# A change to a kernel

A Trainium2 kernel in raw Bass. Each change is traced through the code before it is run; then its result is given, and at the end why.

## The inputs

From the reference program:

~~~python
D_MODEL = 1024
BATCH = 1
SEQ = 256
DEPTH = 1
DEC_BATCH = 8
DEC_SEQ = 1
PAST_LEN = 2048
PAGE_SIZE = 128
N_BRANCH = 4
BR_WIDTH = D_MODEL // 2
N_GROUPS = 4
GROUP_CH = BR_WIDTH // N_GROUPS
CHUNK = 128
CONV_B_WIDTH = 3
POOL_WINDOWS = (2, 4, 8, 16)
POOL_STATE = max(POOL_WINDOWS) - 1
CONF_WIDTH = 31
N_EXPERTS = 64
TOP_K = 8
N_EXPERT_GROUPS = 8
TOPK_GROUPS = 4
D_EXPERT = D_MODEL // 4
D_SHARED = D_EXPERT
ROUTED_SCALE = 2.5
EPS = 1e-6
A_COLS = 2 * BR_WIDTH
B_COLS = 3 * BR_WIDTH
C_COLS = BR_WIDTH
D_COLS = 2 * BR_WIDTH
G_COLS = N_BRANCH * D_MODEL
IN_COLS = A_COLS + B_COLS + C_COLS + D_COLS + G_COLS
IN_SPLITS = (A_COLS, A_COLS + B_COLS, A_COLS + B_COLS + C_COLS, A_COLS + B_COLS + C_COLS + D_COLS)
kernel_name = "hybrid_gated_conv_pool_chunkmlp_moe_decoder_step"
~~~

The reference program's inputs, by name, type and shape:

~~~text
x_prompt: float32 [1, 256, 1024]
x_sample: float32 [8, 1, 1024]
state_conv: float32 [1, 8, 2, 512]
state_pool: float32 [1, 8, 15, 512]
state_conf: float32 [1, 8, 30, 512]
c_prompt: float32 [1, 1024]
c_sample: float32 [8, 1024]
ada_w: float32 [1, 1024, 6144]
ada_b: float32 [1, 6144]
norm1_g: float32 [1, 1024]
norm2_g: float32 [1, 1024]
w_in: float32 [1, 1024, 8192]
sgu_ln_g: float32 [1, 512]
sgu_ln_b: float32 [1, 512]
sgu_w: float32 [1, 4, 128, 128]
sgu_b: float32 [1, 4, 128]
conv_w: float32 [1, 3, 512]
pool_w: float32 [1, 4, 128, 128]
pool_scale: float32 [1, 512]
conf_w: float32 [1, 31, 512]
conf_b: float32 [1, 512]
conf_ln_g: float32 [1, 512]
conf_ln_b: float32 [1, 512]
w_branch: float32 [1, 4, 512, 1024]
w_out: float32 [1, 1024, 1024]
router_w: float32 [1, 1024, 64]
router_bias: float32 [1, 64]
e_gate: float32 [1, 64, 1024, 256]
e_up: float32 [1, 64, 1024, 256]
e_down: float32 [1, 64, 256, 1024]
s_gate: float32 [1, 1024, 256]
s_up: float32 [1, 1024, 256]
s_down: float32 [1, 256, 1024]
final_g: float32 [1024]
~~~

## The kernel

This version passes the check below. Parts that the changes do not touch are left out, as marked.

~~~python
from contextlib import ExitStack
import numpy as np
import concourse.bass as bass
from concourse import mybir
F32 = mybir.dt.float32
F32R = mybir.dt.float32r
I32 = mybir.dt.int32
BF16 = mybir.dt.bfloat16
ALU = mybir.AluOpType
ACT = mybir.ActivationFunctionType
AX = mybir.AxisListType
P = 128
D = 1024
KT = D // P
BR = D // 2
CT = BR // P
SEQ = 256
NS = 8
TOK = SEQ + NS
TILES = [(0, P), (P, P), (2 * P, NS)]
NC_ROWS = NS + 1
# ... lines 22 to 28 left out
BLK = 512
UNIT = BLK // 2
ADA_TILE = 32
# ... lines 32 to 39 stand in the diff
          + [("out", 0), ("out", 1)])
SPLIT = [(kind, j, h) for kind, j in BLOCKS for h in range(2)]
SPLIT_AT = {u: i for i, u in enumerate(SPLIT)}
# ... lines 43 to 47 left out
MIX_ORDER = (2, 0, 1)
FINAL_ORDER = (2, 0, 1)
# ... lines 50 to 57 stand in the diff
            if j == 7:
                out += ["wsT"] + [("hist", n) for n in range(4)] + [("vt", t) for t in range(3)]
# ... lines 60 to 68 left out
        elif kind == "win":
            k, half = (j - 8) // 2, (j - 8) % 2
# ... lines 71 to 90 left out
def bank_of(name):
    return (JOB[name] + FIRST_BANK) % NBANK, JOB[name] // NBANK
# ... lines 93 to 128 left out
SAMPLE_TILE = 32
# ... lines 130 to 132 left out
def bass_decoder_step(nc, x_prompt, x_sample, state_conv, state_pool, state_conf, c_prompt, c_sample,
# ... lines 134 to 139 left out
    with ExitStack() as ctx:
        def sb(name, shape, dt=F32):
            return ctx.enter_context(nc.sbuf_tensor(name, shape, dt))
# ... lines 143 to 150 left out
        def sem(name):
            return ctx.enter_context(nc.semaphore(name))
        psum = ctx.enter_context(nc.psum_tensor("psum", [P, NBANK, 512], F32))
        wexp = sb_twin("wexp", [P, UNROLL, SLOTF])
        rooms = wexp[:, 2:4, :].rearrange("p a n -> p (a n)")
        ring_room = rooms.rearrange("p (s n) -> p s n", s=RING + 2)
        early = wexp[:, 0:2, :].rearrange("p a n -> p (a n)")
# ... lines 158 to 176 left out
        xn = sb_twin("xn", [P, 3, D])
        hT = sb_twin("hT", [P, KT, TOK])
        mod_room = sb_twin("mod_room", [P, 4 * D])
        mod = mod_room[0:NC_ROWS, :]
        bc = sb("bc", [P, 4, D])
        mT = sb_twin("mT", [P, KT, TOK])
        mid = sb_twin("mid", [P, 5 * D + 64])
        AT_V = CT * TOK
        AT_LN, AT_SGU = AT_V + 3 * BR, AT_V + 5 * BR
        dcv = mid[:, 0:CT * TOK].rearrange("p (c t) -> p c t", c=CT)
        v_sb = mid[:, AT_V:AT_LN].rearrange("p (t c) -> p t c", t=3)
# ... lines 188 to 202 stand in the diff
        ident = sb("ident", [P, P])
        lower = sb("lower", [P, P])
# ... lines 205 to 218 left out
        rank_of_job = sb("rank_of_job", [P, NE])
        key_bias = sb("key_bias", [P, NE])
# ... lines 221 to 226 stand in the diff
        epsc = sb("epsc", [P, 1])
        sqrt_first = sb("sqrt_first", [P, 1])
# ... lines 229 to 240 left out
        gcol = sb("gcol", [P, UNROLL, 1])
        token_of = sb("token_of", [P, 2])
# ... lines 243 to 248 stand in the diff
        y_rows = mT[:, :, :].rearrange("p k t -> p (k t)")[:, 0:2 * D].rearrange("p (b d) -> p b d", b=2)
        xg = [xn[:, 0, :], xn[:, 1, :], xn[:, 2, :], bc[:, 2, :]]
        used[0] = 0
        def in_mid(n):
# ... lines 253 to 255 left out
            return mid[:, at:at + n]
# ... lines 257 to 284 left out
        sh_actT = bc[:, 0, 0:2 * TOK].rearrange("p (j t) -> p j t", j=2)
        sh_part = mod_room[:, 2 * D:2 * D + BLK]
# ... lines 287 to 289 left out
        fing = bc[:, 1, :]
        oh = bc[:, 1, 0:6 * P].rearrange("p (b t c) -> p b t c", b=2, t=3)
# ... lines 292 to 298 stand in the diff
                   lst_ready xt_done dma_may_go scatter_row_ready ys_act ys_dve x2_ready
                   ld_fin x_idx x_gat x_y x_sc scattered st_stored c_silu
                   x_norm h_split v_ready ws_ready ld_param pooled_ready g2_rows dconv_ready sq_ready
                   y_split m_split sel_ready h_raw oh_ready list_done shared_taken act_ready
# ... lines 303 to 309 stand in the diff
        gu_full = [sem(f"gu_full{s}") for s in range(UNROLL)]
        down_full = [sem(f"down_full{s}") for s in range(UNROLL)]
        def col(c, r, n=P):
            return prm[0:n, c, r:r + 1]
        def await_full(eng, name):
            b, before = bank_of(name)
            eng.wait_ge(bank_full[b], before + 1)
            return psum[:, b, :]
        def free(ins, name):
            return ins.then_inc(bank_free[bank_of(name)[0]], 1)
        def await_freed(eng, name):
            b, before = bank_of(name)
            eng.wait_ge(bank_free[b], before + 1)
        def rows_of(i, t, n, a, b):
            return mod[0:n, i * D + a:i * D + b] if t == 2 else bc[0:n, i, a:b]
# ... lines 325 to 327 left out
        def unit_source(kind, j, h):
            if kind == "br":
                return w_branch[0, j, :, h * BLK:(h + 1) * BLK].rearrange("(k p) n -> p k n", p=P)
            w = {"win": w_in, "out": w_out}[kind]
# ... lines 332 to 338 stand in the diff
            view = unit_view(u)
            n = view.shape[2] // 2
            return view[:, :, q * n:(q + 1) * n]
        def high_room(u):
            c = SPLIT_AT[u]
            spare = c - len(SPLIT) + 4
            return spare_hi[spare] if spare in (0, 1) else ring_room[:, RING + c % 2, :]
# ... lines 346 to 348 left out
        def await_unit(eng, u):
            i = SPLIT_AT[u]
            eng.wait_ge(ring_full[i % RING], 16 * (i // RING + 1))
# ... lines 352 to 394 left out
        def _(sp):
            sp.dma_start(crow[0:NS], c_sample).then_inc(S["ld_c"], 16)
            sp.dma_start(crow[NS:NC_ROWS], c_prompt).then_inc(S["ld_c"], 16)
            def load(dst, src, name):
                sp.dma_start(dst, src).then_inc(S[name], 16)
            def load_ada(j):
# ... lines 401 to 407 stand in the diff
                load(hist[0:NS * HP, 1, :], state_pool[0].rearrange("s h c -> (s h) c"), "ld_stage")
                for a in range(2):
                    load(hist[0:4 * HF, 2 + a, :], state_conf[0, 4 * a:4 * a + 4].rearrange("s h c -> (s h) c"), "ld_stage")
                load(lnv[:, 0, :], sgu_ln_g.to_broadcast([P, BR]), "ld_param")
                load(lnv[:, 1, :], sgu_ln_b.to_broadcast([P, BR]), "ld_param")
                load(sgub, sgu_b[0:1].rearrange("a g q -> a (g q)").to_broadcast([P, BR]).rearrange("p (g q) -> p g q", g=CT), "ld_param")
                with nc.allow_non_contiguous_dma(reason="one weight per group"):
                    load(w00[:], sgu_w[0, :, 0, 0:1].rearrange("g a -> a g").to_broadcast([NS, CT]), "ld_param")
                load(poolw, pool_w[0].rearrange("g c d -> c g d"), "ld_param")
# ... lines 417 to 427 stand in the diff
                if i == RING - 1:
                    load_parameters()
                n, at = divmod(i - FIRST_BRANCH, PER_BRANCH)
                if i >= FIRST_BRANCH:
                    if (n, at) == (0, 3):
                        await_freed(sp, ("pw", CT - 1))
# ... lines 434 to 436 left out
                    if 0 < n < 4 and at == 2:
                        await_full(sp, ("ada", 3 + 2 * n))
                        load_ada(4 + 2 * n)
                    if n < 4 and at == 5:
                        await_full(sp, ("ada", 4 + 2 * n))
                        load_ada(5 + 2 * n)
            await_full(sp, ("ada", 11))
# ... lines 444 to 446 left out
            for table in (y_even, y_odd):
                for t0, p, a in ((0, P, 2), (SEQ, NS, 1)):
                    sp.dma_start(table[t0:t0 + p * a].rearrange("(p a) (b c) -> p (a b) c", p=p, c=P),
                                 zeros[0:p, :].unsqueeze(1).to_broadcast([p, a * KT, P])).then_inc(S["tables_zero"], 16)
# ... lines 451 to 469 left out
            await_freed(sp, "order")
# ... lines 471 to 500 left out
            def load_added():
                sp.wait_ge(S["x_sc"], 16 * NE * (ROUNDS - 1))
                for t, (t0, n) in enumerate(TILES):
                    sp.dma_start(fin_extra[0:n, t], y_odd[t0:t0 + n]).then_inc(S["x_fin"], 16)
            sp.wait_ge(S["down_done"], 2 * NE)
            extra_passes(sp, longest_list(sp), extra, finish=load_added)
            for m, t in enumerate(FINAL_ORDER):
                t0, n = TILES[t]
# ... lines 509 to 513 left out
        def _(pool):
            n_chain = [0]
            def link(ins):
                n_chain[0] += 1
                ins.then_inc(S["pool_chain"], 1)
                pool.wait_ge(S["pool_chain"], n_chain[0])
# ... lines 520 to 548 left out
            g.iota(full_[:, :, 0], pattern=[[-1, FULL_GROUPS]], base=LARGE - 1, channel_multiplier=0)
            g.iota(full_[:, :, 2], pattern=[[1, FULL_GROUPS]], base=LARGE, channel_multiplier=0)
            g.iota(light[:, :, 1:4:2], pattern=[[2, LIGHT_GROUPS], [1, 2]], base=LARGE + FULL_GROUPS, channel_multiplier=0)
# ... lines 552 to 557 stand in the diff
            g.memset(st[:], 1.0)
            g.memset(bns[:], 1.0)
# ... lines 560 to 568 left out
            def spread(i):
                await_freed(pool, ("ada", 5 + 2 * i))
                if i == 0:
                    await_freed(pool, "wsT")
# ... lines 573 to 576 left out
                g.dma_start(h_table[i:i + 1], mod[NS:NC_ROWS, i * D:(i + 1) * D]).then_inc(S["row_out"], 16)
                pool.wait_ge(S["row_out"], 16 * (i + 1))
                need(pool, S["rows_spread"], 16 * i)
                g.dma_start(bc[:, i, :], h_table[i:i + 1, :].to_broadcast([P, D])).then_inc(S["rows_spread"], 16)
# ... lines 581 to 583 left out
            for m, t in enumerate(MIX_ORDER):
                t0, n = TILES[t]
                pool.wait_ge(S["h2_ready"], m + 1)
                g.dma_start(h_table[t0:t0 + n], xn[0:n, t, :]).then_inc(S["h2_stored"], 16)
# ... lines 588 to 591 left out
            def gather(i, j):
# ... lines 593 to 595 left out
                pool.sem_inc(S["dma_may_go"], 1)
# ... lines 597 to 600 left out
            def scatter(i, j):
# ... lines 602 to 606 left out
                pool.sem_inc(S["dma_may_go"], 1)
# ... lines 608 to 615 left out
            g.dma_start(fing, final_g.rearrange("(a d) -> a d", a=1).to_broadcast([P, D])).then_inc(S["ld_fin"], 16)
# ... lines 617 to 634 left out
            for t in FINAL_ORDER:
                t0, n = TILES[t]
                g.dma_start(fin_y[0:n, t], y_even[t0:t0 + n]).then_inc(fin_ld[t], 16)
            def extra(r, e, n):
                pool.wait_ge(S["x_idx"], n + 1)
                pool.sem_inc(S["dma_may_go"], 1)
# ... lines 641 to 644 left out
                pool.sem_inc(S["dma_may_go"], 1)
# ... lines 646 to 654 left out
        def _(pe):
            mm = nc.tensor.matmul
            def claim(name):
                b, before = bank_of(name)
                need(pe, bank_free[b], before)
                return psum[:, b, :]
            def full(ins, name):
                ins.then_inc(bank_full[bank_of(name)[0]], 1)
# ... lines 663 to 669 left out
            def mm3(out, a, b, start, stop):
                for x, y in ((0, 0), (0, 1), (1, 0)):
                    last = mm(out, a[x], b[y], start=start and x == y == 0, stop=stop and x == 1)
                return last
            def turn(out, src, rows):
                return nc.tensor.transpose(out, src, ident[0:rows, 0:rows])
            pe.wait_ge(S["consts"], 1)
            pe.wait_ge(S["c_silu"], 1)
            out = claim("cT")
# ... lines 679 to 719 stand in the diff
                    out = claim(name)
                    for k in range(KT):
                        if (j, c) == (1, 0):
                            pe.wait_ge(S["h_split"], k + 1)
                        last = mm3(out[:, 0:TOK], [x[:, k, :] for x in w], [as_r(hT_hi[:, k, :]), as_r(hT[:, k, :])],
                                   start=(k == 0), stop=(k == KT - 1))
                    full(last, name)
            def state(name, made_of, src, at, n):
                await_freed(pe, made_of)
# ... lines 729 to 732 left out
            for j in (1, 7, 6, 3, 4, 5, 2, 0):
                columns(j, [("z", j, c) for c in range(CT)])
                if j == 7:
# ... lines 736 to 746 left out
                    await_freed(pe, ("z", 1, CT - 1))
# ... lines 748 to 799 left out
            def turn_h(t):
                t0, n = TILES[t]
# ... lines 802 to 807 left out
            for t, j in MIX_JOBS:
                t0, n = TILES[t]
# ... lines 810 to 822 left out
            def logits(out, t, ks):
                t0, n = TILES[t]
# ... lines 825 to 827 left out
            for t in MIX_ORDER[:2]:
                await_freed(pe, ("h2T", t, 1))
# ... lines 830 to 834 left out
            for h in range(2):
                await_freed(pe, ("h2T", MIX_ORDER[2], h))
# ... lines 837 to 863 left out
            def order_of_experts():
                pe.wait_ge(S["sort_rank"], 1)
                out = claim("order")
                full(mm(out[:, 0:NE], expert[:, :], to_job[:, 0, :], start=True, stop=True), "order")
            def turn_for_sort():
                pe.wait_ge(S["sort_in"], 1)
# ... lines 870 to 873 left out
            def sort():
                await_freed(pe, "sort_turn")
# ... lines 876 to 901 left out
            def shared_down(m):
                t, h = divmod(m, 2)
                t0, n = TILES[t]
# ... lines 905 to 922 left out
            def up(i, j, ks):
                e = UNROLL * i + j
                x, w = xgT[j % 2], w_gu[j]
                if ks[0] == 0:
                    pe.wait_ge(S["xgt_act"], e + 1)
                    pe.wait_ge(S["xgt_dve"], e + 1)
# ... lines 929 to 942 left out
            def turn_act(i, j):
# ... lines 944 to 946 left out
                if rows_used(i, j) == QUARTER:
                    turn(psum[:, 2, 0:P], act[:, j % 2, 0:P], P).then_inc(S["tact_done"], 1)
# ... lines 949 to 952 left out
            def down(i, j):
                e = UNROLL * i + j
                a, w = actT[:, j % 2], w_dn[j]
                pe.wait_ge(S["actT_ready"], e + 1)
# ... lines 957 to 981 left out
            def last_sum(a, t, h, first=False):
                t0, n = TILES[t]
                out = psum[SAMPLE_TILE * h:SAMPLE_TILE * h + n, SAMPLE_BANK, :] if t == 2 else psum[:, LAST_BANKS[t][h], :]
                y = raw_rows if t == 2 else y_rows
                return mm(out, to_token[:, a, t0:t0 + n], y[:, a, h * BLK:(h + 1) * BLK], start=first, stop=(a == 1),
                          tile_position=(0, SAMPLE_TILE * h if t == 2 else 0))
            def sum_rows(i, t):
                t0, n = TILES[t]
# ... lines 990 to 994 left out
            def sums_of_large(i, j):
                e = UNROLL * i + j
                if j == 2:
                    pe.wait_ge(S["xgt_act"], e + 2)
                    pe.wait_ge(S["xgt_dve"], e + 2)
                    sum_rows(i, 0)
                if j == 3:
                    pe.wait_ge(S["xgt_act"], e + 2)
                    pe.wait_ge(S["xgt_dve"], e + 2)
# ... lines 1004 to 1012 left out
            def first_sums_of_large():
                rows_ready(UNROLL * LAST + 1)
                pe.wait_ge(S["to_token_ready"], SUMMED + 1)
                pe.wait_ge(S["xgt_act"], NE)
                pe.wait_ge(S["xgt_dve"], NE)
# ... lines 1018 to 1106 left out
        def _(ac):
            n_chain = [0]
            def link(ins):
                n_chain[0] += 1
                ins.then_inc(S["act_chain"], 1)
                ac.wait_ge(S["act_chain"], n_chain[0])
            def load(dst, src, name):
                ac.dma_start(dst, src).then_inc(S[name], 16)
# ... lines 1115 to 1121 stand in the diff
            load(prow[R_CONVW:R_CONVW + 3], conv_w[0], "ld_prow")
# ... lines 1123 to 1128 stand in the diff
                    last = F(xn[0:n, t, :], x_sb[0:n, t, :], ACT.Square, accum_out=st[0:n, t, 0:1])
                link(last)
                F(st[:, :, 1], st[:, :, 0], ACT.Sqrt, scale=1.0 / D, bias=epsc[:, 0:1]).then_inc(done, 1)
# ... lines 1132 to 1134 left out
            def split_until(end):
                for m in range(n_split[0], min(end, 2 * len(SPLIT))):
                    u, q = SPLIT[m // 2], m % 2
                    if q == 0:
                        await_unit(ac, u)
                    if u == ("out", 0, 0):
                        ac.wait_ge(S["dconv_ready"], 1)
# ... lines 1142 to 1148 stand in the diff
                    F(as_r(high(u, q)), low(u, q), ACT.Copy).then_inc(S["w_hi"], 1)
                n_split[0] = max(n_split[0], end)
            def while_pe_on(kind, j, h, q):
                split_until(2 * SPLIT_AT[kind, j, h] + q + AHEAD)
            def h_high(k):
# ... lines 1154 to 1168 stand in the diff
                h_high(4 * half + 3)
                split_until(2 * half + 2)
            def z_out(j, func, dst, reader):
                for c in range(CT):
                    while_pe_on("win", j, c // 2, c % 2)
                    b = await_full(ac, ("z", j, c))
                    if reader:
                        await_freed(ac, ("z", reader, c))
                    free(F(dst(c), b[:, 0:TOK], func), ("z", j, c))
            def state_rows(name, rows, h, prompt, sample):
                b = await_full(ac, name)
                free(F(rows[0:h + NS, :], b[0:h + NS, :], ACT.Copy), name)
                await_freed(ac, name)
                ac.dma_start(prompt[0, 0], rows[0:h, :]).then_inc(S["st_stored"], 16)
                ac.dma_start(sample[0, :, h - 1, :], rows[h:h + NS, :]).then_inc(S["st_stored"], 16)
            z_out(1, ACT.Gelu, lambda c: v_cols[:, c, :], None)
            z_out(7, ACT.Sigmoid, lambda c: tmpT[:, c, :], None)
            for c in range(CT):
                while_pe_on("win", 6, c // 2, c % 2)
                if c == 1:
                    ac.wait_ge(S["v_mean"], 1)
                    F(st[:, :, 6], st[:, :, 5], ACT.Sqrt, bias=epsc[:, 0:1]).then_inc(S["v_std"], 1)
# ... lines 1191 to 1196 left out
            ac.dma_start(chunk_v_s[0, :, 0, :], v_sb[0:NS, 2, :]).then_inc(S["v_stored"], 16)
# ... lines 1198 to 1202 left out
            def split_y(n, k):
                if n == 0:
                    await_freed(ac, ("pw", CT - 1))
                else:
                    await_full(ac, ("pr", BR_ORDER[n - 1], KT - 1))
                if k == 1:
                    await_freed(ac, ("z", 2, CT - 1))
                elif k != 2:
                    ac.wait_ge(S["ya_ready" if k == 0 else "yd_ready"], CT)
                F(as_r(y_hi), ybr[:, k], ACT.Copy).then_inc(S["y_hi_ready"], 1)
            def merged_high(q):
                ac.wait_ge(S["mrg_ready"], q + 1)
                F(as_r(m_hi[:, 2 * q:2 * q + 2, :]), mT[:, 2 * q:2 * q + 2, :], ACT.Copy).then_inc(S["m_hi_ready"], 1)
            for n, k in enumerate(BR_ORDER):
                if n < 3:
                    split_y(n, k)
                else:
                    await_freed(ac, "cmean")
                    F(tmpT[:, :, :], dcv[:, :, :], ACT.Square).then_inc(S["sq_ready"], 1)
                for d in range(KT):
                    while_pe_on("win", 8 + 2 * k + d // 4, d // 2 % 2, d % 2)
                    b = await_full(ac, ("zg", k, d))
                    if n:
                        await_freed(ac, ("pr", BR_ORDER[n - 1], d))
# ... lines 1227 to 1230 left out
                    if n == 3 and d == 3:
                        ac.wait_ge(S["dn_ready"], 1)
                        for c in range(CT):
                            F(ybr[:, 3, c, :], dcv[:, c, :], ACT.Silu, scale=col(c, R_CLNG), bias=col(c, R_CLNB)).then_inc(S["yd_ready"], 1)
# ... lines 1235 to 1241 left out
            def h2_out(t):
                t0, n = TILES[t]
# ... lines 1244 to 1246 left out
            for m, t in enumerate(MIX_ORDER):
                t0, n = TILES[t]
                ac.wait_ge(S["x2_ready"], X2_AT[t])
                link(F(squares[0:n, :], x_sb[0:n, t, :], ACT.Square, accum_out=st[0:n, t, 0:1]))
                F(st[0:n, t, 1:2], st[0:n, t, 0:1], ACT.Sqrt, scale=1.0 / D, bias=epsc[0:n, 0:1]).then_inc(S["x2_sq"], 1)
# ... lines 1252 to 1266 left out
            def rows_out(i, j):
# ... lines 1268 to 1271 left out
                F(xgT[j % 2][:, 0:4, 0:n], psum[:, 5, :].rearrange("p (k c) -> p k c", k=4)[:, :, 0:n], ACT.Copy).then_inc(S["xgt_act"], 1)
            def act_out(i, j):
# ... lines 1274 to 1278 left out
                F(actT[:, j % 2, :, 0:n], psum[:, 2, 0:at].rearrange("p (h c) -> p h c", h=2)[:, :, 0:n], ACT.Copy).then_inc(S["actT_ready"], 1)
            def gate_out(i, j):
# ... lines 1281 to 1285 left out
                F(silu[0:n, j % 2, 0:width], psum[CAP - n:CAP, j % 2, 0:width], ACT.Silu).then_inc(S["silu_ready"], 1)
            def y_out(i, j):
# ... lines 1288 to 1306 left out
                F(y_rows[0:n, j % 2, 0:BLK], psum[CAP - n:CAP, 3, :], ACT.Copy).then_inc(S["ys_act"], 1)
            def raw_out(j):
# ... lines 1309 to 1320 left out
                else:
                    F(raw_rows[rows, a, 0:BLK], psum[CAP - n:CAP, 3, :], ACT.Copy).then_inc(S["bank3_copied"], 1)
# ... lines 1323 to 1351 left out
            def extra(r, e, n):
                ac.wait_ge(S["x_gu"], n + 1)
                F(silu[:, 0, :], psum[:, 0, 0:FE], ACT.Silu).then_inc(S["x_silu"], 1)
                ac.wait_ge(S["x_tact"], n + 1)
                F(actT[:, 0], psum[:, 2, 0:2 * P].rearrange("p (h c) -> p h c", h=2), ACT.Copy).then_inc(S["x_actT"], 1)
            extra_passes(ac, longest, extra, finish=lambda: ac.wait_ge(S["x_added"], 1))
            F(sqrt_first[:], epsc[:], ACT.Sqrt)
            for m, t in enumerate(FINAL_ORDER):
                n = TILES[t][1]
                ac.wait_ge(S["fin_red"], m + 1)
                link(F(xn[0:n, t, :], x_sb[0:n, t, :], ACT.Square, accum_out=st[0:n, t, 0:1]))
                F(st[0:n, t, 1:2], st[0:n, t, 0:1], ACT.Sqrt, scale=1.0 / D, bias=epsc[0:n, 0:1]).then_inc(S["fin_sq"], 1)
        @block.vector
        def _(ve):
            n_chain = [0]
            V = nc.vector
            def mark(ins):
                n_chain[0] += 1
                ins.then_inc(S["dve_chain"], 1)
                return n_chain[0]
            def link(ins):
                ve.wait_ge(S["dve_chain"], mark(ins))
# ... lines 1374 to 1382 left out
            V.tensor_copy(tab[:, :, :, 0], tokid[:].unsqueeze(2).to_broadcast([P, 3, NE]))
# ... lines 1384 to 1387 left out
            V.memset(expert[NE:P, :], 0.0)
            for e in range(FIXED):
# ... lines 1390 to 1396 stand in the diff
                    u, q = SPLIT[m // 2], m % 2
                    ve.wait_ge(S["w_hi"], m + 1)
                    V.tensor_tensor(as_r(low(u, q)), low(u, q), as_r(high(u, q)).bitcast(F32), ALU.subtract).then_inc(S["w_lo"], 1)
                n_low[0] = max(n_low[0], end)
            def while_pe_on(kind, j, h, q):
                lows_until(2 * SPLIT_AT[kind, j, h] + q + BEHIND + 1)
            def ada_out(j):
                b = await_full(ve, ("ada", j))
                for q in range(4):
# ... lines 1406 to 1422 stand in the diff
            def h_samples(k):
                if k == 0:
                    ve.wait_ge(S["h_raw"], 1)
                link(V.tensor_tensor(hT[:, k, SEQ:TOK], hT[:, k, SEQ:TOK], G1[:, k, 0:NS], ALU.mult))
                V.tensor_tensor(hT[:, k, SEQ:TOK], hT[:, k, SEQ:TOK], S1[:, k, 0:NS], ALU.add).then_inc(S["h_ready"], 1)
            ve.wait_ge(S["x_sq"], 1)
# ... lines 1429 to 1457 stand in the diff
                b = await_full(ve, ("vt", t))
                link(V.bn_stats(bns[0:n, t, 0:6], b[0:n, :]))
                return V.bn_aggr(st[0:n, t, 4:6], bns[0:n, t, 0:6])
            def v_scaled(t):
                n = TILES[t][1]
                free(V.tensor_scalar(v_sb[0:n, t, :], psum[0:n, bank_of(("vt", t))[0], :], st[0:n, t, 4:5], st[0:n, t, 7:8], ALU.subtract, ALU.mult), ("vt", t))
# ... lines 1464 to 1473 left out
            def short_taps(h):
                for c in range(CT):
# ... lines 1476 to 1480 left out
                    else:
                        ve.wait_ge(S["dve_chain"], short[c])
                        V.scalar_tensor_tensor(ybr[:, 1, c, 0:SEQ], cgP[:, c, h:h + SEQ], w, ybr[:, 1, c, 0:SEQ], ALU.mult, ALU.add)
                        short[c] = mark(V.scalar_tensor_tensor(ybr[:, 1, c, SEQ:], past, w, ybr[:, 1, c, SEQ:], ALU.mult, ALU.add))
            def pooled(c):
                win = 2 << c
                await_freed(ve, ("z", 5, c))
# ... lines 1488 to 1504 left out
                V.scalar_tensor_tensor(ybr[:, 2, c, SEQ:], part, 1.0 / win, new, ALU.mult, ALU.subtract).then_inc(S["pooled_ready"], 1)
            taps = [0] * CT
            def conf_taps(h):
                for c in range(CT):
# ... lines 1509 to 1511 left out
                    else:
                        ve.wait_ge(S["dve_chain"], taps[c])
# ... lines 1514 to 1533 left out
            for c in range(CT):
                b = await_full(ve, ("z", 6, c))
                await_freed(ve, ("z", 7, c))
# ... lines 1537 to 1543 left out
            for c in range(CT):
                while_pe_on("win", 3, c // 2, c % 2)
                if c < 3:
                    await_freed(ve, ("vt", c))
# ... lines 1548 to 1551 left out
            await_freed(ve, ("z", 6, CT - 1))
            for c in range(CT):
                b = await_full(ve, ("z", 4, c))
                await_freed(ve, ("z", 3, c))
# ... lines 1556 to 1558 left out
            await_freed(ve, ("z", 4, CT - 1))
# ... lines 1560 to 1563 left out
            for c in range(CT):
                b = await_full(ve, ("z", 2, c))
                ve.wait_ge(S["dve_chain"], short[c])
# ... lines 1567 to 1574 left out
            for c in range(CT):
# ... lines 1576 to 1579 left out
                await_freed(ve, ("sg", c))
                await_freed(ve, ("z", 0, c))
# ... lines 1582 to 1594 left out
            for n, k in enumerate(BR_ORDER):
# ... lines 1596 to 1598 left out
                for d in range(KT):
# ... lines 1600 to 1605 left out
                    if n == 3 and d == 2:
                        await_freed(ve, "cvar")
                        link(V.reciprocal(stat[:, 1, :], stat[:, 0, :]))
                        V.tensor_tensor(dcv[:, :, :], dcv[:, :, :], stat[:, 1:2, :].to_broadcast([P, CT, TOK]), ALU.mult).then_inc(S["dn_ready"], 1)
# ... lines 1610 to 1617 left out
                if n == 2:
                    ve.wait_ge(S["dve_chain"], n_chain[0])
                    ve.sem_inc(S["dconv_ready"], 1)
                for d in range(KT):
                    b = await_full(ve, ("pr", k, d))
                    await_freed(ve, ("zg", k, d))
                    to = mT if n == 0 else sg
                    free(V.tensor_tensor(to[:, d, :], b[:, 0:TOK], sg[:, d, :], ALU.mult), ("pr", k, d))
                    if d == 3:
                        ada_out(5 + 2 * n)
                        if n == 2:
                            await_freed(ve, ("ada", 9))
                            V.scalar_tensor_tensor(mod[:, 2 * D:3 * D], mod[:, 2 * D:3 * D], 1.0, bc[0:NC_ROWS, 2, :], ALU.add, ALU.mult).then_inc(S["g2_rows"], 1)
                    if d % 2 == 0:
                        continue
                    if n:
                        await_freed(ve, ("pr", k, d))
                        ins = V.tensor_tensor(mT[:, d - 1:d + 1, :], mT[:, d - 1:d + 1, :], sg[:, d - 1:d + 1, :], ALU.add)
                        ins.then_inc(S["mrg_ready"] if n == 3 else S["sg_used"], 1)
# ... lines 1637 to 1641 left out
                if 0 < n < 3:
                    ve.wait_ge(S["sg_used"], n * KT // 2)
# ... lines 1644 to 1647 left out
            for t, j in MIX_JOBS:
                t0, n = TILES[t]
# ... lines 1650 to 1653 left out
                await_freed(ve, ("mix", t, j))
                V.tensor_tensor(x_sb[0:n, t, a], x_sb[0:n, t, a], xn[0:n, t, a], ALU.add).then_inc(S["x2_ready"], 1)
# ... lines 1656 to 1661 left out
                V.scalar_tensor_tensor(xn[0:n, t, :], xn[0:n, t, :], st[0:n, t, 2:3], rows_of(1, t, n, 0, D), ALU.mult, ALU.add).then_inc(S["h2_ready"], 1)
# ... lines 1663 to 1750 left out
                V.tensor_copy(xgT[j % 2][:, 4:8, 0:n], psum[:, 6, :].rearrange("p (k c) -> p k c", k=4)[:, :, 0:n]).then_inc(S["xgt_dve"], 1)
# ... lines 1752 to 1847 left out
            def sort_in():
                V.tensor_copy(slot_gate[:, :, 0, :], posm[:])
                V.tensor_copy(slot_gate[:, :, 1, :], tab[:, :, :, 1]).then_inc(S["sort_in"], 1)
# ... lines 1851 to 1869 left out
                V.tensor_copy(tab_job[:, :, :, 4], rest).then_inc(S["job_ready"], 1)
# ... lines 1871 to 2024 left out
~~~

## The check

Each version is built for the chip and then run in the instruction-level simulator with its race detector on. The run must end, and the outputs must be finite and agree with the reference within bounds. A version can fail by a data race, a semaphore race, a deadlock, NaN or inf, wrong values, a read of memory that it has not written, or a refusal by the build. The simulator fills memory that was never written with NaN and refuses most reads of bytes that still belong to an earlier tile.

## Change 1, to the kernel above

~~~diff
--- before.py
+++ after.py
@@ -32,8 +32,8 @@
 ADA_COLS = BLK // 4
 RING = 4
 NBANK = 8
-R_CONFW, R_CONVW, R_CONFB, R_CLNG, R_CLNB, R_PSC, R_N1G = 0, 31, 34, 35, 36, 37, 38
-NPROW = 40
+R_CONFW, R_CONVW, R_CONFB, R_CLNG, R_CLNB, R_PSC, R_N1G, R_ADAB = 0, 31, 34, 35, 36, 37, 38, 40
+NPROW = 44
 BR_ORDER = (2, 1, 0, 3)
 BLOCKS = ([("win", j) for j in (1, 7, 6, 3, 4, 5, 2, 0)]
           + [x for k in BR_ORDER for x in (("win", 8 + 2 * k), ("win", 9 + 2 * k), ("br", k))]
@@ -50,8 +50,7 @@
 X2_AT = {t: MIX_JOBS.index((t, 1)) + 1 for t in MIX_ORDER}
 LIST_BANK = 7
 def jobs_of_mixer():
-    out = ["cT", ("ada", 0)] + [("hT", k) for k in range(KT)]
-    out += ["prow0", ("ada", 1), ("modT", 0), ("ada", 2), ("modT", 1), ("modT", 2), ("ada", 3), ("modT", 3)]
+    out = ["cT", "ada_first"] + [("hT", m) for m in range(KT // 2)] + ["hT_samples", "prow0", "modT"]
     for kind, j in BLOCKS:
         if kind == "win" and j < 8:
             out += [("z", j, c) for c in range(CT)]
@@ -188,15 +187,15 @@
         lnv = mid[:, AT_LN:AT_SGU].rearrange("p (a c) -> p a c", a=2)
         sgub, poolw, wsT = [mid[:, AT_SGU + n * BR:AT_SGU + (n + 1) * BR].rearrange("p (g q) -> p g q", g=CT) for n in range(3)]
         crow = mid[0:NC_ROWS, 0:D]
-        ada_room = [rooms[:, a * KT * BLK:(a + 1) * KT * BLK] for a in range(3)] + [early[:, 0:KT * BLK], mid[:, AT_V:AT_V + KT * BLK]]
+        ada_room = mid[:, AT_V:AT_V + KT * BLK]
+        ada_slab = [ring_room[:, k, :] for k in range(RING + 2)] + [early[:, k * 4 * BLK:(k + 1) * 4 * BLK] for k in range(KT - RING - 2)]
         sh_gu = mid[:, CT * TOK:CT * TOK + 2 * KT * FE].rearrange("p (a k f) -> p k a f", a=2, k=KT)
         xgT = [mid[:, at:at + D].rearrange("p (k c) -> p k c", k=KT) for at in (0, 4 * D)]
         w00 = sb("w00", [NS, CT])
-        wdiag = sb("wdiag", [NS, CT, NS])
         router = sb("router", [P, (KT + 1) * NE])
         rtw = router[:, 0:KT * NE].rearrange("p (k e) -> p k e", k=KT)
         rtb = router[:, KT * NE:]
-        cT = sb("cT", [P, KT, NC_ROWS])
+        cT = sb("cT", [P, KT, ADA_TILE])
         prm = sb("prm", [P, CT, NPROW])
         S1 = sb("S1", [P, KT, NC_ROWS])
         G1 = sb("G1", [P, KT, NC_ROWS])
@@ -221,6 +220,7 @@
         keys = sb("keys", [P, 2, NE])
         rank = sb("rank", [P, 2])
         to_job = sb("to_job", [P, 2, NE])
+        wdiag = keys[0:NS, 0, 0:CT * NS].rearrange("p (c s) -> p c s", c=CT)
         ident_two = sb("ident_two", [P, NE])
         expert = sb("expert", [P, P])
         order_i = sb("order_i", [1, NE], I32)
@@ -243,6 +243,7 @@
         hist = mT[:, :, :].rearrange("p k t -> p (k t)")[:, 0:4 * BR].rearrange("p (n c) -> p n c", n=4)
         hTf = hT[:, :, :].rearrange("p k t -> p (k t)")
         prow = bc[0:NPROW, 3, 0:BR]
+        first_mod = bc[:, 1, 0:BLK].rearrange("p (j c) -> p j c", j=4)
         wsr = bc[:, 0, 0:BR].rearrange("p (g q) -> p g q", g=CT)
         st_rows = bc[:, 3, :].rearrange("p (a c) -> p a c", a=2)
         st_conf, st_conv, st_pool = st_rows[:, 0, :], st_rows[:, 1, :], bc[:, 1, 0:BR]
@@ -292,7 +293,7 @@
         bank_full = [sem(f"bank_full{b}") for b in range(NBANK)]
         bank_free = [sem(f"bank_free{b}") for b in range(NBANK)]
         ring_full = [sem(f"ring_full{s}") for s in range(RING)]
-        ada_full = [sem(f"ada_full{s}") for s in range(4)]
+        ada_full = [sem(f"ada_full{s}") for s in range(KT)]
         names = """cnt_ready ld_c ya_ready v_stored row_out rows_spread sh_load ld_mod2 consts tables_zero x2_sq
                    sh_down_load h2_stored up_done down_done shared_done x_xt x_w tokens_in to_token_ready bank3_copied bank4_gated y_high_ready sum_full sum_chain token_step last_sum x_fin x_gated x_added
                    fin_ready out_done pool_chain ld_stage wg_masked states_done w_hi w_lo h2_ready
@@ -303,7 +304,7 @@
                     tact_done x_oh x_list x_xgt x_gu x_act x_tact x_actT
                    x_dn act_chain ld_x x_sq g1_ready h_prompt h_ready h_hi v_mean
                    v_std y_hi_ready dn_ready yd_ready mrg_ready m_hi_ready
-                   silu_ready x_silu fin_red fin_sq dve_chain ld_mod sg_used  xgt_act xgt_dve actT_ready sort_in sort_rank job_ready ld_prow x_shift""".split()
+                   silu_ready x_silu fin_red fin_sq dve_chain slab_used first_mod_ready sg_used  xgt_act xgt_dve actT_ready sort_in sort_rank job_ready ld_prow x_shift""".split()
         S = {n: sem(n) for n in names}
         fin_ld = [sem(f"fin_ld{t}") for t in range(3)]
         gathered = [sem(f"gathered{b}") for b in range(UNROLL)]
@@ -332,7 +333,7 @@
             at = j * BLK + h * UNIT
             return w[0, :, at:at + UNIT].rearrange("(k p) n -> p k n", p=P)
         def ada_view(j):
-            return ada_room[min(j, 4)].rearrange("p (k n) -> p k n", k=KT)
+            return ada_room.rearrange("p (k n) -> p k n", k=KT)
         def unit_view(u):
             return ring_room[:, SPLIT_AT[u] % RING, :].rearrange("p (k n) -> p k n", k=CT if u[0] == "br" else KT)
         def low(u, q):
@@ -401,7 +402,6 @@
                 src = ada_w[0, :, j * BLK:(j + 1) * BLK].rearrange("(k p) n -> p k n", p=P)
                 sp.dma_start(ada_view(j), src).then_inc(ada_full[j % 4], 16)
             def load_parameters():
-                await_full(sp, ("modT", 3))
                 load(mod[:, :], ada_b[0:1, 2 * D:].to_broadcast([NC_ROWS, 4 * D]), "ld_mod2")
                 load(wsr, sgu_w[0].rearrange("g p q -> p g q"), "ld_stage")
                 load(hist[0:NS * HC, 0, :], state_conv[0].rearrange("s h c -> (s h) c"), "ld_stage")
@@ -417,11 +417,11 @@
                 load(rtw, router_w[0].rearrange("(p k) e -> p k e", k=KT), "ld_param")
                 load(rtb, router_bias.to_broadcast([P, NE]), "ld_param")
                 load(bc[0:NC_ROWS, 2, :], norm2_g.to_broadcast([NC_ROWS, D]), "ld_param")
-            for j in range(4):
-                load_ada(j)
+            for k in range(KT):
+                sp.dma_start(ada_slab[k], ada_w[0, k * P:(k + 1) * P, 0:2 * D]).then_inc(ada_full[k], 16)
             for i, u in enumerate(SPLIT):
                 if i < RING:
-                    await_full(sp, ("ada", i // 2))
+                    sp.wait_ge(S["slab_used"], i + 1)
                 else:
                     await_full(sp, last_job(SPLIT[i - RING], 1))
                 sp.dma_start(unit_view(u), unit_source(*u)).then_inc(ring_full[i % RING], 16)
@@ -552,6 +552,7 @@
             g.iota(full_[:, :, 1:4:2], pattern=[[2, FULL_GROUPS], [1, 2]], base=OVER_QUARTER, channel_multiplier=0)
             g.iota(light[:, :, 0:4:2], pattern=[[2, LIGHT_GROUPS], [1, 2]], base=OVER_QUARTER + 2 * FULL_GROUPS, channel_multiplier=0)
             g.memset(to_job[:], 0.0)
+            g.memset(cT[:], 0.0)
             g.memset(gluP[:, :, 0:HF], 0.0)
             g.memset(zcP[:, :, 0:HP], 0.0)
             g.memset(cgP[:, :, 0:HC], 0.0)
@@ -679,41 +680,54 @@
             for k in range(KT):
                 last = turn(out[:, k * NC_ROWS:(k + 1) * NC_ROWS], crow[:, k * P:(k + 1) * P], NC_ROWS)
             full(last, "cT")
+            await_freed(pe, "cT")
+            def ada_first(ks):
+                if ks[0] == 0:
+                    claim("ada_first")
+                out = psum[:, bank_of("ada_first")[0], :]
+                for k in ks:
+                    pe.wait_ge(ada_full[k], 16)
+                    w = ada_slab[k].rearrange("p (j q c) -> p q j c", j=4, q=4)
+                    for q in range(4):
+                        last = mm(out[q * ADA_TILE:(q + 1) * ADA_TILE, :].rearrange("p (j c) -> p j c", j=4), cT[:, k, :], w[:, q],
+                                  start=(k == 0), stop=(k == KT - 1), tile_position=(0, q * ADA_TILE))
+                    if k < KT - 1:
+                        last.then_inc(S["slab_used"], 1)
+                    else:
+                        full(last, "ada_first")
             def ada(j):
-                await_freed(pe, "cT")
                 pe.wait_ge(ada_full[j % 4], 16 * (j // 4 + 1))
                 w = ada_view(j)
                 out = claim(("ada", j))
                 for k in range(KT):
                     for q in range(4):
-                        last = mm(out[q * ADA_TILE:q * ADA_TILE + NC_ROWS, 0:ADA_COLS], cT[:, k, :], w[:, k, q * ADA_COLS:(q + 1) * ADA_COLS],
+                        last = mm(out[q * ADA_TILE:q * ADA_TILE + NC_ROWS, 0:ADA_COLS], cT[:, k, 0:NC_ROWS], w[:, k, q * ADA_COLS:(q + 1) * ADA_COLS],
                                   start=(k == 0), stop=(k == KT - 1), tile_position=(0, q * ADA_TILE))
                 full(last, ("ada", j))
-            def turn_mod(j):
-                await_freed(pe, ("ada", j))
-                out = claim(("modT", j))
-                for c in range(CT):
-                    last = turn(out[:, c * NC_ROWS:(c + 1) * NC_ROWS], mod[:, (CT * j + c) * P:(CT * j + c + 1) * P], NC_ROWS)
-                full(last, ("modT", j))
-            ada(0)
+            ada_first(range(4))
             pe.wait_ge(S["x_norm"], 3)
+            for m in range(KT // 2):
+                out = claim(("hT", m))
+                for a in range(2):
+                    k = 2 * m + a
+                    for t in range(2):
+                        last = turn(out[:, a * SEQ + t * P:a * SEQ + (t + 1) * P], xn[:, t, k * P:(k + 1) * P], P)
+                full(last, ("hT", m))
+            out = claim("hT_samples")
             for k in range(KT):
-                out = claim(("hT", k))
-                for t, (t0, n) in enumerate(TILES):
-                    last = turn(out[:, t0:t0 + n], xn[0:n, t, k * P:(k + 1) * P], n)
-                full(last, ("hT", k))
-            pe.wait_ge(S["ld_prow"], 7 * 16)
+                last = turn(out[:, k * NS:(k + 1) * NS], xn[0:NS, 2, k * P:(k + 1) * P], NS)
+            full(last, "hT_samples")
+            pe.wait_ge(S["ld_prow"], 8 * 16)
             out = claim("prow0")
             for c in range(CT):
                 last = turn(out[:, c * NPROW:(c + 1) * NPROW], prow[:, c * P:(c + 1) * P], NPROW)
             full(last, "prow0")
-            ada(1)
-            turn_mod(0)
-            ada(2)
-            turn_mod(1)
-            turn_mod(2)
-            ada(3)
-            turn_mod(3)
+            ada_first(range(4, KT))
+            out = claim("modT")
+            for j in range(4):
+                pe.wait_ge(S["first_mod_ready"], j + 1)
+                last = turn(out[:, j * P:(j + 1) * P], first_mod[:, j, :], P)
+            full(last, "modT")
             def columns(j, names, first=0):
                 for c, name in enumerate(names, first):
                     w = parts("win", j, c // 2, c % 2)
@@ -1115,7 +1129,6 @@
             F = nc.scalar.activation
             load(x_sb[:, 0:2, :], x_prompt[0].rearrange("(t p) d -> p t d", p=P), "ld_x")
             load(x_sb[0:NS, 2, :], x_sample[:, 0, :], "ld_x")
-            load(mod[:, 0:2 * D], ada_b[0:1, 0:2 * D].to_broadcast([NC_ROWS, 2 * D]), "ld_mod")
             ac.wait_ge(S["ld_c"], 32)
             F(crow[:, :], crow[:, :], ACT.Silu).then_inc(S["c_silu"], 1)
             load(prow[R_CONFW:R_CONFW + 31], conf_w[0], "ld_prow")
@@ -1123,6 +1136,7 @@
             for r, p in ((R_CONFB, conf_b), (R_CLNG, conf_ln_g), (R_CLNB, conf_ln_b), (R_PSC, pool_scale)):
                 load(prow[r:r + 1], p, "ld_prow")
             load(prow[R_N1G:R_N1G + 2], norm1_g.rearrange("a (r c) -> (a r) c", r=2), "ld_prow")
+            load(prow[R_ADAB:R_ADAB + 4], ada_b[0:1, 0:2 * D].rearrange("a (r c) -> (a r) c", r=4), "ld_prow")
             def row_norm(src_sem, value, done):
                 ac.wait_ge(src_sem, value)
                 for t, (t0, n) in enumerate(TILES):
@@ -1142,7 +1156,7 @@
                     elif u == ("out", 0, 1):
                         await_full(ac, ("pr", 1, KT - 1))
                     elif m < AHEAD:
-                        await_full(ac, ("ada", 2))
+                        ac.wait_ge(S["slab_used"], RING + 2)
                     else:
                         held = SPLIT[m // 2 - (4 if u[0] == "out" else 2)]
                         await_full(ac, last_job(held, q))
@@ -1154,15 +1168,18 @@
                 ac.wait_ge(S["h_prompt"], k + 1)
                 ac.wait_ge(S["h_ready"], k + 1)
                 F(as_r(hT_hi[:, k, :]), hT[:, k, :], ACT.Copy).then_inc(S["h_hi"], 1)
-            for k in range(KT):
-                b = await_full(ac, ("hT", k))
-                free(F(hT[:, k, :], b[:, 0:TOK], ACT.Copy), ("hT", k))
-            await_freed(ac, ("hT", KT - 1))
+            for m in range(KT // 2):
+                b = await_full(ac, ("hT", m))
+                free(F(hT[:, 2 * m:2 * m + 2, 0:SEQ], b[:, :].rearrange("p (a t) -> p a t", a=2), ACT.Copy), ("hT", m))
+            b = await_full(ac, "hT_samples")
+            free(F(hT[:, :, SEQ:TOK], b[:, 0:KT * NS].rearrange("p (k s) -> p k s", k=KT), ACT.Copy), "hT_samples")
+            await_freed(ac, "hT_samples")
             ac.sem_inc(S["h_raw"], 1)
+            split_until(1)
+            ac.wait_ge(S["g1_ready"], 1)
             for half in range(2):
-                ac.wait_ge(S["g1_ready"], half + 1)
                 for k in range(4 * half, 4 * half + 4):
-                    await_freed(ac, ("hT", k))
+                    await_freed(ac, ("hT", k // 2))
                     F(hT[:, k, 0:SEQ], hT[:, k, 0:SEQ], ACT.Identity, scale=G1[:, k, NS:NC_ROWS], bias=S1[:, k, NS:NC_ROWS]).then_inc(S["h_prompt"], 1)
                     if k % 4:
                         h_high(k - 1)
@@ -1390,7 +1407,7 @@
                 last = V.tensor_scalar(key_bias[:, e:e + 1], key_bias[:, e:e + 1], RANK_SCALE * (FIXED - e), None, ALU.add)
             link(last)
             b = await_full(ve, "cT")
-            free(V.tensor_copy(cT[:].rearrange("p k r -> p (k r)"), b[:, 0:KT * NC_ROWS]), "cT")
+            free(V.tensor_copy(cT[:, :, 0:NC_ROWS], b[:, 0:KT * NC_ROWS].rearrange("p (k r) -> p k r", k=KT)), "cT")
             n_low = [0]
             def lows_until(end):
                 for m in range(n_low[0], min(end, 2 * len(SPLIT))):
@@ -1406,17 +1423,22 @@
                     at = (j if j < 4 else j - 4) * BLK + q * ADA_COLS
                     last = V.tensor_tensor(mod[:, at:at + ADA_COLS], b[q * ADA_TILE:q * ADA_TILE + NC_ROWS, 0:ADA_COLS], mod[:, at:at + ADA_COLS], ALU.add)
                 free(last, ("ada", j))
-            def shift_out(j):
-                b = await_full(ve, ("modT", j))
-                free(V.tensor_copy(S1[:, CT * j:CT * (j + 1), :].rearrange("p k r -> p (k r)"), b[:, 0:CT * NC_ROWS]), ("modT", j))
-            def gain_out(j):
-                b = await_full(ve, ("modT", j))
-                gain = prm[:, :, R_N1G + j - 2:R_N1G + j - 1].to_broadcast([P, CT, NC_ROWS])
-                ins = V.scalar_tensor_tensor(G1[:, CT * (j - 2):CT * (j - 1), :], b[:, 0:CT * NC_ROWS].rearrange("p (c r) -> p c r", c=CT), 1.0, gain,
-                                             ALU.add, ALU.mult)
-                free(ins, ("modT", j))
-                await_freed(ve, ("modT", j))
-                ve.sem_inc(S["g1_ready"], 1)
+            def by_column(row):
+                return prm[:, :, row:row + 2].rearrange("p q j -> p j q").unsqueeze(3).to_broadcast([P, 2, CT, NC_ROWS])
+            def first_mod_out():
+                b = await_full(ve, "ada_first")
+                for j in range(4):
+                    last = V.tensor_copy(first_mod[:, j, :], b[:, j * P:(j + 1) * P])
+                    last.then_inc(S["first_mod_ready"], 1)
+                await_freed(ve, "prow0")
+                link(V.tensor_scalar(prm[:, :, R_ADAB + 2:R_ADAB + 4], prm[:, :, R_ADAB + 2:R_ADAB + 4], 1.0, None, ALU.add))
+                b = await_full(ve, "modT")[:, :].rearrange("p (j q r) -> p j q r", j=4, q=CT)[:, :, :, 0:NC_ROWS]
+                shift, gain = [t[:].rearrange("p (j q) r -> p j q r", j=2) for t in (S1, G1)]
+                free(V.tensor_tensor(shift, b[:, 0:2], by_column(R_ADAB), ALU.add), "ada_first")
+                free(V.tensor_tensor(gain, b[:, 2:4], by_column(R_ADAB + 2), ALU.add), "modT")
+                await_freed(ve, "modT")
+                V.tensor_tensor(gain, gain, by_column(R_N1G), ALU.mult).then_inc(S["g1_ready"], 1)
+                ve.wait_ge(S["g1_ready"], 1)
             def h_low(k):
                 ve.wait_ge(S["h_hi"], k + 1)
                 V.tensor_tensor(as_r(hT[:, k, :]), hT[:, k, :], as_r(hT_hi[:, k, :]).bitcast(F32), ALU.subtract).then_inc(S["h_split"], 1)
@@ -1429,29 +1451,14 @@
             link(V.reciprocal(st[:, :, 2], st[:, :, 1]))
             for t, (t0, n) in enumerate(TILES):
                 V.tensor_scalar(xn[0:n, t, :], x_sb[0:n, t, :], st[0:n, t, 2:3], None, ALU.mult).then_inc(S["x_norm"], 1)
-            ve.wait_ge(S["ld_mod"], 16)
-            ada_out(0)
             b = await_full(ve, "prow0")
             free(V.tensor_copy(prm[:].rearrange("p c r -> p (c r)"), b[:, 0:CT * NPROW]), "prow0")
-            ada_out(1)
-            shift_out(0)
-            ada_out(2)
-            shift_out(1)
-            await_freed(ve, "prow0")
-            gain_out(2)
-            for k in range(CT):
+            first_mod_out()
+            lows_until(1)
+            for k in range(KT):
                 h_samples(k)
                 if k:
                     h_low(k - 1)
-            h_low(CT - 1)
-            ada_out(3)
-            gain_out(3)
-            for k in range(CT, KT):
-                h_samples(k)
-                if k > CT:
-                    h_low(k - 1)
-                else:
-                    lows_until(1)
             h_low(KT - 1)
             def v_stats(t):
                 n = TILES[t][1]
~~~

### Trace

1. Hunks in order.
- Constants: R_ADAB=40, NPROW=44.
- `jobs_of_mixer`: the opening 18 jobs become 9, so later JOB numbers fall by 9.
- `ada_room` is one room in `mid`; `ada_slab` is six ring slots and two pieces of `early`; `wdiag` moves into `keys`; `cT` is 32 wide; `first_mod` takes bc[:,1,0:512].
- `ada_full` has 8 semaphores; `slab_used` and `first_mod_ready` are new, `ld_mod` goes.
- SP: eight slab loads, ring waits on `slab_used`, the modT wait in `load_parameters` goes.
- Pool: memset of `cT`.
- PE: `ada_first` in two parts, paired hT, `hT_samples`, one `modT`.
- ACT: ada_b into `prow`, another slab wait, new hT copies, one `g1_ready`.
- DVE: `first_mod_out`, one loop over KT.

2. Do the slabs fit? A win unit takes KT*UNIT = 8*256 = 2048 columns, and `unit_view` spreads a whole ring slot as k=8, so a slot is 2048. A slab `ada_w[0, k*P:(k+1)*P, 0:2*D]` is 2048 columns. k=0..5 fill slots 0..5; k=6,7 fill early[0:4096], the extent that the old `early[:, 0:KT * BLK]` had. Sizes agree.

3. Can a slot be overwritten while PE reads it? `last.then_inc(S["slab_used"], 1)` sits on the q=3 matmul, and the Trainium skill's TensorE page says matmuls complete in program order, so count k+1 means slabs 0..k are read. SP waits i+1: 1 for slot 0, 4 for slot 3. ACT's first highs go to `ring_room[:, RING + c % 2, :]`, slots 4 and 5, and wait `slab_used` >= RING+2 = 6, reached at k=5. Seven increments exist, so 6 is reachable. No overwrite.

4. ada_full after reuse: slab 0 gives ada_full[0]=16. `load_ada(4)` raises it to 32; `ada(4)` waits 16*(4//4+1)=32. j=8 waits 48. j=7 uses ada_full[3] at 32, j=11 at 48. The constants still suit. All later loads shown use j>=5, and j=4's load is in left-out lines.

5. The first product. `w = ada_slab[k].rearrange("p (j q c) -> p q j c")`, w[:, q] is [128,4,128], so column j*512+q*128+c goes to PSUM partition 32q+r, column 128j+c. The output is 512 fp32, one bank. Each q starts at k=0 in its own quadrant, so the four start flags clear separate zero regions. Between k=3 and k=4 PE writes other banks only (hT at jobs 2..5, samples 6, prow0 7), so the open group survives. The second call has ks[0]=4 and makes no second claim.

6. Are rows 9..31 of each quadrant defined? lhsT is `cT[:, k, :]`, 32 columns. DVE writes columns 0..8; Pool's `g.memset(cT[:], 0.0)` supplies the rest. DVE copies after `await_full(ve, "cT")`, which PE signals after `pe.wait_ge(S["consts"], 1)`. The consts increment is in left-out lines. If it follows the memset, both the DVE write and the PE read are ordered. The printed lines do not contradict that, but they do not prove it either.

7. Transpose and layout. `first_mod[:, j, :]` is [128,128] with partition 32q+r; its turn gives modT[c, 128j+32q+r]. The DVE view "(j q r)" cut to r<9 matches S1's "(j q) r" with k=4j+q: column index 512j+128q+c = 128k+c. Bias: prow row 40+j holds ada_b[512j..], and prm[p,q,40+j] = ada_b[512j+128q+p]; `by_column` permutes to j q and broadcasts r. Rows 42,43 get 1.0 added, then `gain` is multiplied by rows 38,39. That equals (scale+1+bias)*norm1. Values match the old formula.

8. Operand legality: each new tensor_tensor takes at most one PSUM input, fp32, with three free dimensions. The scalar-operand page names a tensor_tensor layout of three 3-D patterns, and an operand's partitions stand outside the step pairs, so three free dimensions fit. All writes to PSUM are PE's.

9. Bank counters. cT is job 0, modT job 8: same bank, before=1. `claim("modT")` needs one free, given by the cT copy. ada_first is job 1, and the next user is z(1,0) at job 9, before=1. It is freed by `free(V.tensor_tensor(shift, ...), "ada_first")`, later than the four copies. PE has also waited first_mod_ready 4, so all copies have read. modT is freed by the gain add; the shift also reads that bank, but PE waited for the shift's own increment at job 9 before it reaches job 16. Both readers are covered.

10. DVE hazards. `link` orders the in-place add on prm; `await_freed(ve, "modT")` (count 2) orders the gain add before the multiply; `ve.wait_ge(S["g1_ready"], 1)` orders the multiply before h_samples. S1 was written before the gain add on the same strict-FIFO queue; the gain's increment waits behind it. ACT reads S1 and G1 after `g1_ready`. It holds.

11. A cycle? ACT's `split_until(1)` waits unit 0 and slab_used 6. PE reaches k=5 after hT, samples and prow0, whose banks are unused, so it needs no ACT copy; it needs x_norm, issued by DVE after `x_sq`, and ld_prow = 8*16: conf_w, conv_w, four vectors, norm1, ada_b make 8. DVE's `lows_until(1)` waits w_hi 1, which ACT gives before its own g1 wait. Then DVE k=1 issues h_samples(1) and h_low(0), waiting h_hi 1; ACT's k=1 gives it. At k=4 DVE has h_samples(4) out and waits h_hi 4, given by `h_high(4 * half + 3)` with half=0. At the end h_low(7) waits h_hi 8 from h_high(7). No cycle.

12. The removed waits. The modT wait before `load(mod[:, :], ...)` guarded reads of mod by the old turns; ada 0..3 no longer write or read mod. The other parameter targets are bc rows 0 and 2, hist in mT, and mid from 1056+1536 up; `crow` ends at 1024. None meets first_mod (bc row 1) or prow (bc row 3). st_pool reuses bc row 1 only after state matmuls that follow the modT turns in PE order. ld_mod has no waiter left in the printed lines.

13. hT pairs: out columns a*256+t*128 fill 512; ACT writes hT[:, 2m:2m+2, 0:256], samples 64 columns into 256..263. `await_freed(ac, ("hT", k // 2))` covers k=0..7 with m=0..3. Sound.

14. `wdiag` in `keys` takes 8 partitions by 32 of 64 columns. Its writer and the early writers of keys are left out; the sort stage is far later. SBUF growth is cT +736 bytes, prm +64, wdiag -128: about 672 bytes, total not formable. FIRST_BANK is left out; the opening shrinks from 18 to 9, so later banks rotate unless it follows the job count.

15. Weighing: no fault follows from the printed lines. The riskiest new access is PE's read of cT's padding, closed by the consts wait if the memset precedes that increment. Remaining doubt lies in that increment, FIRST_BANK and keys' early use. The forecast is a pass.

Verdict before the run: it passes the check (chance of passing: 77 in 100).

### Result

The version passed the check. It also gave the right result on a Trainium2 chip.

## Why change 1 passed

A near version deadlocked:

~~~text
DeadlockException: Deadlock detected!
simulate(): machine quiescent with 18 timeline(s) still parked — deadlock:
  core 0 I-1208: parked on SemWait { wait: SyncWait { sync_type: semaphore, id: 112, ant_name: Some("bank_free4"), wait_mode: sem_ge_imm, wait_value: Some(1), wait_reg: None }, receive_overhead_ns: 12 }
  core 0 I-6366: parked on SemWait { wait: SyncWait { sync_type: semaphore, id: 104, ant_name: Some("bank_full4"), wait_mode: sem_ge_imm, wait_value: Some(2), wait_reg: None }, receive_overhead_ns: 8 }
[cut]
~~~

From that version to this one:

~~~diff
--- before.py
+++ after.py
@@ -1435,5 +1435,5 @@
                 b = await_full(ve, "modT")[:, :].rearrange("p (j q r) -> p j q r", j=4, q=CT)[:, :, :, 0:NC_ROWS]
                 shift, gain = [t[:].rearrange("p (j q) r -> p j q r", j=2) for t in (S1, G1)]
-                V.tensor_tensor(shift, b[:, 0:2], by_column(R_ADAB), ALU.add)
+                free(V.tensor_tensor(shift, b[:, 0:2], by_column(R_ADAB), ALU.add), "ada_first")
                 free(V.tensor_tensor(gain, b[:, 2:4], by_column(R_ADAB + 2), ALU.add), "modT")
                 await_freed(ve, "modT")
~~~

The easiest place to break was the bank accounting. The new opening has nine jobs, so `("z", 1, 0)` is job 9 and shares a bank with `"ada_first"`, job 1. `claim` runs `need(pe, bank_free[b], before)` with before = 9 // 8 = 1, so that bank must receive one free. The only one comes from `free(V.tensor_tensor(shift, b[:, 0:2], by_column(R_ADAB), ALU.add), "ada_first")`. It is issued after the four copies out of the bank, and PE has already waited for `first_mod_ready` 4, so the copies are done when the bank is reused.

The near version has the same add without `free`. Its run parks one wait on `bank_free4` at 1, likely PE's claim for `("z", 1, 0)`, and another on `bank_full4` at 2, likely ACT's `await_full(ac, ("z", j, c))` in `z_out(1, ...)`, since before + 1 = 2. Both values fit job 9. The rule comes from the kernel's own code: every job whose bank a later job claims must free it once, because later claims count the frees. The message confirms the missing one.

The trace in hindsight. The forecast was right. Step 9 decided it: it named the shift's free on `"ada_first"` and the claim of z(1,0) with before=1, the very count that the near version lacks. Step 12 is false in "The other parameter targets are bc rows 0 and 2, hist in mT, and mid": `load(w00[:], ...)`, `load(rtw, ...)` and `load(rtb, ...)` also go to `w00` and `router`; these are separate buffers, so its conclusion stands. Steps 6 and 14 rested on left-out lines: the `consts` increment, FIRST_BANK and the early use of `keys`. The pass settles for the checker that the padding of `cT` is written in time and that the banks fit. Bank 4 for job 1 makes FIRST_BANK likely 3, modulo 8.

To carry over. When a change renames or merges PSUM jobs under counted per-bank semaphores, check that each new job is freed exactly once, after its last reader, and compute the count that the next job in that bank waits for.
